# A change to a kernel

A Trainium2 kernel in Tile for eight cores. Each change is traced through the code before it is run; then its result is given, and at the end why.

## The inputs

From the reference program:

~~~python
D_MODEL = 1024
BATCH = 1
SEQ = 512
DEPTH = 2
GRID_W = 64
CTX_LEN = 256
HEAD_DIM = 64
BLOCK = 128
EPS = 1e-6
ROPE_THETA = 10000.0
NEG_INF = -1e30
A_HEADS = 4
A_KV_HEADS = 2
WINDOW = 128
B_HEADS = 4
B_Q_RANK = 192
B_KV_RANK = 128
B_NOPE = 64
B_ROPE = 32
B_V = 64
C_HEADS = 4
C_QK = 32
C_V = 64
D_HEADS = 4
D_KV_HEADS = 2
N_EXPERTS = 16
CAPACITY_FACTOR = 2
D_EXPERT = 1024
A_COLS = A_HEADS * HEAD_DIM + 2 * A_KV_HEADS * HEAD_DIM
B_COLS = B_Q_RANK + B_KV_RANK + B_ROPE
C_COLS = 4 * C_HEADS * C_QK + C_HEADS * C_V
D_COLS = D_HEADS * HEAD_DIM + 2 * D_KV_HEADS * HEAD_DIM
IN_COLS = A_COLS + B_COLS + C_COLS + D_COLS
COL_SPLITS = (A_COLS, A_COLS + B_COLS, A_COLS + B_COLS + C_COLS)
MIX_WIDTH = A_HEADS * HEAD_DIM + B_HEADS * B_V + C_HEADS * C_V + D_HEADS * HEAD_DIM
kernel_name = "hybrid_parallel_heads_diffusion_block"
_drawn_inputs = setup_float32
def setup_float32(seed: int = 0) -> dict:
    key = jax.random.key(0)
    ks = jax.random.split(key, 24)
    D, L = D_MODEL, DEPTH
    def nrm(i, shape, s):
        return jax.random.normal(ks[i], shape, jnp.float32) * s
    def gain(i, shape):
        return 1.0 + nrm(i, shape, 0.02)
    return {
        "x": nrm(0, (BATCH, SEQ, D), 1.0),
        "c": nrm(1, (BATCH, D), 1.0),
        "ctx": nrm(2, (BATCH, CTX_LEN, D), 1.0),
        "c_ctx": nrm(3, (D,), 1.0),
        "w_mod": nrm(4, (L, D, 6 * D), 0.5 * D ** -0.5),
        "b_mod": nrm(5, (L, 6 * D), 0.02),
        "g_attn": gain(6, (L, D)),
        "g_ffn": gain(7, (L, D)),
        "w_in": nrm(8, (L, D, IN_COLS), D ** -0.5),
        "a_sink": nrm(9, (L, A_HEADS), 0.5),
        "b_q_norm": gain(10, (L, B_Q_RANK)),
        "b_w_uq": nrm(11, (L, B_Q_RANK, B_HEADS * (B_NOPE + B_ROPE)), B_Q_RANK ** -0.5),
        "b_kv_norm": gain(12, (L, B_KV_RANK)),
        "b_w_ukv": nrm(13, (L, B_KV_RANK, B_HEADS * (B_NOPE + B_V)), B_KV_RANK ** -0.5),
        "c_lambda": nrm(14, (L, 4, C_QK), 0.1),
        "c_subln": gain(15, (L, C_V)),
        "d_q_norm": gain(16, (L, HEAD_DIM)),
        "d_k_norm": gain(17, (L, HEAD_DIM)),
        "w_out": nrm(18, (L, MIX_WIDTH, D), MIX_WIDTH ** -0.5),
        "w_router": nrm(19, (L, D, N_EXPERTS), D ** -0.5),
        "w_gate": nrm(20, (L, N_EXPERTS, D, D_EXPERT), D ** -0.5),
        "w_up": nrm(21, (L, N_EXPERTS, D, D_EXPERT), D ** -0.5),
        "w_down": nrm(22, (L, N_EXPERTS, D_EXPERT, D), D_EXPERT ** -0.5),
        "g_final": gain(23, (D,)),
    }
def setup_float32(seed=0):
    import zlib
    import numpy as np
    out = dict(_drawn_inputs(seed))
    spreads = {}
    factors = {'g_attn': 8.0,
     'g_ffn': 5.832,
     'a_sink': 8.0,
     'b_q_norm': 8.0,
     'b_w_uq': 2.691,
     'b_kv_norm': 8.0,
     'c_lambda': 2.997,
     'c_subln': 8.0,
     'd_q_norm': 8.0,
     'd_k_norm': 8.0,
     'g_final': 2.905}
    for name, (base, spread) in spreads.items():
        noise = np.random.default_rng([zlib.crc32(name.encode()), seed]).standard_normal(out[name].shape)
        drawn = base * np.exp(spread * noise) if base else spread * noise
        out[name] = __import__('jax').numpy.asarray(drawn.astype(out[name].dtype))
    for name, factor in factors.items():
        out[name] = (out[name] * factor).astype(out[name].dtype)
    return out
def setup_inputs():
    return {k: jnp.asarray(v).astype(jnp.bfloat16) for k, v in setup_float32(0).items()}
~~~

## The kernel

This version passes the check below. Parts that the changes do not touch are left out, as marked.

~~~python
import math
import ml_dtypes
import numpy as np
import concourse.bass as bass
from concourse import mybir
C8 = ("core_a", "core_b", "hbm")
G8 = [list(range(8))]
BF, F16, F32 = mybir.dt.bfloat16, mybir.dt.float16, mybir.dt.float32
ALU, ACTF, AX = mybir.AluOpType, mybir.ActivationFunctionType, mybir.AxisListType
P, D, T, NLAT, NCTX = 128, 1024, 96, 64, 32
EPS = 1e-6
DEPTH = 2
CHUNKS_COL = (0, 1, 3, 4)
NKB = 13
NVH = 12
VW = 129
def input_shard_spec():
    return {
        "x": (None, C8, None),
        "ctx": (None, C8, None),
        "c": (None, C8),
        "c_ctx": (C8,),
        "w_mod": (None, C8, None),
        "w_gate": (None, C8, None, None),
        "w_up": (None, C8, None, None),
        "w_down": (None, C8, None, None),
    }
# ... lines 28 to 60 left out
def kernel(tc, ins, outs):
    nc = tc.nc
    V, S, PE, PL, SY = nc.vector, nc.scalar, nc.tensor, nc.gpsimd, nc.sync
    def bc(ap, shape, *axes):
        for a in axes:
            ap = ap.unsqueeze(a)
        return ap.to_broadcast(shape)
# ... lines 68 to 76 left out
    iota_np = np.tile(np.arange(64, dtype=np.float32)[None] - 1000.0, (P, 1))
    iota_d = nc.inline_tensor(iota_np, name="iotam")
    def pool(name, bufs=1, **kw):
        return tc.tile_pool(name=name, bufs=bufs, **kw)
    with pool("const") as cst, pool("wslot", 5) as wsl, pool("wfix") as wfx, pool("small", 2) as sm:
        psum = {}
        class Banks:
            def __init__(self, name, pairs, singles, proj=0):
                self.cm = pool(name, space=bass.MemoryType.PSUM)
                self.n = (pairs, singles, proj)
            def __enter__(self):
                psum["p"], psum["n"] = self.cm.__enter__(), self.n
            def __exit__(self, *a):
                self.cm.__exit__(*a)
        def big():
            return psum["p"].tile([P, 1024], F32, name="big", tag="big", bufs=psum["n"][0])
        def one(shape=None, dt=F32):
            return psum["p"].tile(shape or [P, 512], dt, name="one", tag="one", bufs=psum["n"][1])
        def pjt():
            return psum["p"].tile([P, 512], F32, name="pj", tag="pj", bufs=psum["n"][2])
        def gate(dst, ev):
            PL.tensor_copy(dst, ev)
        pid = SY.partition_id()
        ccb = cst.tile([P, 2], BF, name="ccb")
        SY.dma_start(out=ccb[:, 0:1], in_=ins["c"][:, :].rearrange("a p -> p a"))
        SY.dma_start(out=ccb[:, 1:2], in_=ins["c_ctx"][:].unsqueeze(1))
        wm = [wsl.tile([P, 8192], BF, name="wslot") for _ in range(2)]
        xin = wm[0][0:T, 6144:7168]
        SY.dma_start(out=xin[0:64, :], in_=ins["x"][0])
        SY.dma_start(out=xin[64:96, :], in_=ins["ctx"][0])
        SY.dma_start(out=wm[0][:, 0:2048], in_=ins["w_mod"][0, :, 0:2048])
        c16 = cst.tile([P, 3 * P], BF, name="c16")
        SY.dma_start(out=c16[:], in_=cst16_d[:, :])
        identb, trib, onesb = c16[:, 0:P], c16[:, P:2 * P], c16[:, 2 * P:3 * P]
        id32 = cst.tile([P, P], F32, name="id32")
        SY.dma_start(out=id32[:], in_=id32_d[:, :])
        rows = cst.tile([P, P], BF, name="rows")
# ... lines 114 to 116 left out
        rows2 = cst.tile([8, P], BF, name="rows2")
        def win_src(l):
            return ins["w_in"][l].rearrange("(k p) c -> p k c", p=P)
        def load_bd(l):
            wbc = wfx.tile([P, 8, 1120], BF, name="wbc")
            return [wbc, None]
        def load_ad():
            return wsl.tile([P, 8, 1024], BF, name="wslot")
        def dma_b(w, l):
            SY.dma_start(out=w[0][:, :, 0:352], in_=win_src(l)[:, :, 512:864])
        def dma_d(w, l):
            SY.dma_start(out=w[1][:, :, 512:1024], in_=win_src(l)[:, :, 1632:2144])
        def dma_a(w, l):
            SY.dma_start(out=w[1][:, :, 0:512], in_=win_src(l)[:, :, 0:512])
        def dma_c(w, l):
            SY.dma_start(out=w[0][:, :, 352:864], in_=win_src(l)[:, :, 864:1376])
            SY.dma_start(out=w[0][:, :, 864:1120], in_=win_src(l)[:, :, 1376:1632])
        def load_b(l):
            uq = wfx.tile([P, 2, 384], BF, name="uq")
            SY.dma_start(out=uq[:, 0, :], in_=ins["b_w_uq"][l, 0:128])
            SY.dma_start(out=uq[0:64, 1, :], in_=ins["b_w_uq"][l, 128:192])
            ukv = wfx.tile([P, 512], BF, name="ukv")
            SY.dma_start(out=ukv[:], in_=ins["b_w_ukv"][l])
            return uq, ukv
        def load_wout(l, ev=None):
            w = wfx.tile([P, 8, D], BF, name="wout")
            s = ins["w_out"][l].rearrange("(k p) c -> p k c", p=P)
            for q in range(4):
                if ev is not None:
                    gate(w[:, 2 * q, 0:1], ev)
                SY.dma_start(out=w[:, 2 * q:2 * q + 2, :], in_=s[:, 2 * q:2 * q + 2, :])
            return w
        def load_exp(l, i, ev=None):
            e, nm = divmod(i, 3)
            w = wsl.tile([P, 8, D], BF, name="wslot")
            s = ins[("w_gate", "w_up", "w_down")[nm]][l, e].rearrange("(k p) c -> p k c", p=P)
            for q in range(4):
                if ev is not None:
                    gate(w[:, 2 * q, 0:1], ev)
                SY.dma_start(out=w[:, 2 * q:2 * q + 2, :], in_=s[:, 2 * q:2 * q + 2, :])
            return w
        rope = cst.tile([T, 96], F32, name="rope")
        SY.dma_start(out=rope[:], in_=rope_d[bass.ds(pid * T, T), :])
        bn_b = cst.tile([T, 2, 320], BF, name="bn_b")
        SY.dma_start(out=bn_b[:, :, 0:192], in_=ins["b_q_norm"][:, :].partition_broadcast(T))
        SY.dma_start(out=bn_b[:, :, 192:320], in_=ins["b_kv_norm"][:, :].partition_broadcast(T))
        win = load_bd(0)
        win[1] = load_ad()
# ... lines 165 to 167 left out
        dn_b = cst.tile([T, 2, 2, 64], BF, name="dn_b")
# ... lines 169 to 171 left out
        ones32 = cst.tile([P, P], F32, name="ones32")
        V.memset(ones32[:], 1.0)
        mhalf = cst.tile([P, 8], F32, name="mhalf")
        V.memset(mhalf[:], -0.5)
        NS = (64, 32)
        qA = [cst.tile([P, 2, 4, n], F16, name="qA%d" % n) for n in NS]
        qD = [cst.tile([P, 2, 4, n], F16, name="qD%d" % n) for n in NS]
        qB = [cst.tile([P, 2, 4, n], F16, name="qB%d" % n) for n in NS]
        qC = [cst.tile([P, 2, 4, 2, n], F16, name="qC%d" % n) for n in NS]
        qR = [cst.tile([T, 4, n], F16, name="qR%d" % n) for n in NS]
        for q in qC:
            PL.memset(q[:], 0.0)
        cols = cst.tile([P, P], F32, name="cols")
        mods = cst.tile([P, 2, 48, 2], F32, name="mods")
        xT = cst.tile([P, 8, T], F32, name="xT")
        cc4 = cst.tile([P, 4], BF, name="cc4")
        ident16 = cst.tile([P, P], F16, name="ident16")
        dn, sub = dn_b, cst.tile([T, 2, 64], F32, name="sub")
        neglam = cst.tile([T, 2], F32, name="neglam")
        wr = cst.tile([P, 2, 8, 16], F32, name="wr")
        wrm = cst.tile([P, 2, 2, 8, 16], F32, name="wrm")
        rbias = cst.tile([T, 2, 16], F32, name="rbias")
        snk = cst.tile([P, 2, 3], F32, name="snk")
        nsnk = cst.tile([P, 2, 3], F32, name="nsnk")
        maskS = cst.tile([P, 512], BF, name="maskS")
        maskT = cst.tile([P, 512], BF, name="maskT")
        iotam = cst.tile([P, 64], F32, name="iotam")
        cols2 = cst.tile([P, 8], F32, name="cols2")
        lam_init = [0.8 - 0.6 * math.exp(-0.3 * l) for l in range(2)]
        def mod_mm(dst, jobs):
            pt = one()
            for n, (w, c0) in enumerate(jobs):
                PE.matmul(pt[:, 4 * n:4 * n + 4], lhsT=w[:, c0:c0 + 128], rhs=cc4[:], start=True, stop=True)
            V.tensor_reduce(dst, pt[:, 0:4 * len(jobs)].rearrange("p (n h c) -> p n c h", h=2, c=2), AX.X, ALU.add)
        def gains(l, which):
            sc = mods[:, l, 8 + 24 * which:16 + 24 * which, :]
            g = cols[:, 16 * which + 8 * l:16 * which + 8 * l + 8]
            V.scalar_tensor_tensor(sc, sc, 1.0, bc(g, [P, 8, 2], 2), ALU.add, ALU.mult)
        def allgather_mod(dst, mine):
            with tc.collective(replica_groups=G8, shared_outs=[dst[:]], sems=1) as cc:
                inc = cc.remote_dma_broadcast_einops(dst[:], mine[:].rearrange("p a b -> p (a b)"), remote_sem=cc.sems[0], repeat="R p f -> S p R f")
                cc.wait_inc(cc.sems[0], inc, acquire=[dst[:]])
        def late_small():
            rb = wm[1][:, 6144:6400].rearrange("p (l k e) -> p l k e", l=2, k=8)
            SY.dma_start(out=rb, in_=ins["w_router"][:, :, :].rearrange("l (k p) e -> p l k e", p=P))
            PL.tensor_copy(wr[:], rb)
            SY.dma_start(out=rows2[:], in_=ins["g_final"][:].rearrange("(a b) -> a b", b=P))
            SY.dma_start(out=maskS[:], in_=ms_d[bass.ds(pid * P, P), :])
            SY.dma_start(out=maskT[:], in_=mt_d[bass.ds(pid * P, P), :])
            SY.dma_start(out=iotam[:], in_=iota_d[:, :])
            sub_b = wm[1][0:T, 6656:6784].rearrange("p (a b) -> p a b", a=2)
            lam_b = wm[1][0:T, 6400:6656].rearrange("p (a b c) -> p a b c", a=2, b=4)
            snk_b = wm[1][:, 6784:6792]
            SY.dma_start(out=snk_b, in_=ins["a_sink"][:, :].rearrange("a b -> (a b)").partition_broadcast(P))
            SY.dma_start(out=sub_b, in_=ins["c_subln"][:, :].partition_broadcast(T))
            SY.dma_start(out=lam_b, in_=ins["c_lambda"][:, :, :].partition_broadcast(T))
            lt = cst.tile([T, 2, 2, 32], F32, name="lt")
            lv = lam_b.rearrange("p l (a b) c -> p l a b c", b=2)
            PL.tensor_tensor(lt[:], lv[:, :, :, 0, :], lv[:, :, :, 1, :], ALU.mult)
            ls = cst.tile([T, 2, 2], F32, name="ls")
            V.tensor_reduce(ls[:], lt[:], AX.X, ALU.add)
            S.activation(ls[:], ls[:], ACTF.Exp)
            PL.tensor_tensor(neglam[:], ls[:, :, 1], ls[:, :, 0], ALU.subtract)
            for l in range(2):
                PL.tensor_scalar(neglam[:, l:l + 1], neglam[:, l:l + 1], -lam_init[l], 1.0, ALU.add, ALU.mult)
                PL.tensor_scalar(sub[:, l], sub_b[:, l], 1.0 - lam_init[l], 1.0, ALU.mult, ALU.mult)
            sv = snk_b.rearrange("p (l k j) -> p l k j", l=2, k=2)
            for j in range(2):
                PL.tensor_copy(snk[64 * j:64 * j + 64, :, 0:2], sv[64 * j:64 * j + 64, :, :, j])
            for kv in range(2):
                for j in range(2):
                    p0 = 64 * kv + 32 * j
                    PL.tensor_copy(snk[p0:p0 + 32, :, 2:3], sv[p0:p0 + 32, :, kv, j:j + 1])
            PL.tensor_scalar(nsnk[:], snk[:], -8.0, 1.0, ALU.mult, ALU.mult)
        def rsqrt_(t, v, scale, bias):
            u = sm.tile([t.shape[0], t.free_size()], F32, name="rsu%d" % t.free_size(), bufs=2)
            V.tensor_scalar(u[:], v, scale, bias, ALU.mult, ALU.add)
            PL.tensor_tensor(t, u[:], mhalf[0:t.shape[0], 0:t.free_size()], ALU.pow)
        def ssq_mm(pt, sq, w):
            for k in range(8):
                PE.matmul(pt[0:w, 0:1], lhsT=sq[:, k, 0:w], rhs=ones32[:, 0:1], start=(k == 0), stop=(k == 7))
        def inv_rms(w, actp):
            sq = actp.tile([P, 8, T], F32, name="sq")
            pt = one()
            for z in (0, 4):
                S.activation(sq[:, z:z + 4, 0:w], xT[:, z:z + 4, 0:w], ACTF.Square)
            ssq_mm(pt, sq, w)
            rc = actp.tile([T, 1], F32, name="rc")
            rsqrt_(rc[0:w], pt[0:w, 0:1], 1.0 / D, EPS)
            return rc
        def residual(po, l, g0, d0, n, w, actp):
            pv_ = po[:, 0:128 * n].rearrange("p (n c) -> p n c", c=128)
            for sg in range(2 if w == T else 1):
                a, b = ((0, 64), (64, 96))[sg]
                tmp = actp.tile([P, n, b - a], F32, name="tmp%d" % sg, bufs=2)
                V.tensor_tensor(tmp[:], pv_[:, :, a:b], bc(mods[:, l, g0 + d0:g0 + d0 + n, sg], [P, n, b - a], 2), ALU.mult)
                (PL if sg else V).tensor_tensor(xT[:, d0:d0 + n, a:b], xT[:, d0:d0 + n, a:b], tmp[:], ALU.add)
        def split(hi, lo, src):
            S.copy(hi, src)
            V.tensor_tensor(lo, src, hi, ALU.subtract)
        scale = {"A": 0.125, "D": 0.125, "B": 96.0 ** -0.5, "C": 32.0 ** -0.5}
        KB = {"B": (0, 0), "D": (0, 5), "A": (1, 0), "C": (1, 2)}
        VB = {"B": (0, 0), "D": (0, 4), "A": (1, 0), "C": (1, 2)}
        NK = (7, 6)
        for l in range(DEPTH):
# ... lines 277 to 281 left out
            with pool("attn%d" % l) as at:
                hh = at.tile([P, 8, T], F16, name="hh")
                hl = at.tile([P, 8, T], F16, name="hl")
                banks = Banks("psq%d" % l, 0, 4, 4)
                banks.__enter__()
                with pool("norm%d" % l) as nm_:
                    if l == 0:
                        ccs = nm_.tile([P, 2], F32, name="ccs")
# ... lines 290 to 295 left out
                        mp0 = nm_.tile([P, 16, 2], F32, name="mp0")
                        ma0 = nm_.tile([P, 8, 32], F32, name="ma0")
# ... lines 298 to 308 left out
                    if l == 0:
                        sqr = nm_.tile([T, D], F32, name="sqr")
                        rc0 = nm_.tile([T, 1], F32, name="rc0")
                        S.activation(sqr[:], xin, ACTF.Square, accum_out=rc0[:])
                        rc = nm_.tile([T, 1], F32, name="rc")
# ... lines 314 to 316 left out
                    dgn = nm_.tile([T, T], F32, name="dgn")
# ... lines 318 to 334 left out
                    xg_ = nm_.tile([P, 8, T], F32, name="xg_")
                    h32 = nm_.tile([P, 8, T], F32, name="h32")
# ... lines 337 to 344 left out
                with pool("kv%d" % l) as kvt:
                    kT = [kvt.tile([P, NK[x], 8, T], F16, name="kT%d" % x) for x in range(2)]
                    vg = [kvt.tile([P, 6, 6 * VW], F16, name="vg%d" % x) for x in range(2)]
                    ksend1 = kvt.tile([P, NK[1], T], F16, name="ksend1")
                    vsend1 = kvt.tile([T, 6, VW], F16, name="vsend1")
                    with pool("proj%d" % l) as pj:
                        def proj(dst, wt, c0, n):
                            i = 0
                            for hx in (hh, hl):
                                for k in range(8):
                                    PE.matmul(dst, lhsT=hx[:, k, :], rhs=wt[:, k, c0:c0 + n], start=(i == 0), stop=(i == 15))
                                    i += 1
                        ksend = [pj.tile([P, NK[0], T], F16, name="ksend0"), ksend1]
                        vsend = [pj.tile([T, 6, VW], F16, name="vsend0"), vsend1]
# ... lines 359 to 361 left out
                        def vput(kind, src, n):
                            x, h0 = VB[kind]
                            S.copy(vsend[x][:, h0:h0 + n, 0:64], src)
                            V.tensor_tensor(vsend[x][:, h0:h0 + n, 65:129], src, vsend[x][:, h0:h0 + n, 0:64], ALU.subtract)
                        def do_rope(dst1, dst2, src, cos, sin, H, half):
                            t1 = pj.tile([T, 512], F32, name="rt1", tag="rt1", bufs=2)
                            t2 = pj.tile([T, 512], F32, name="rt2", tag="rt2", bufs=1)
                            a = t1[:, 0:H * 2 * half].rearrange("p (h s d) -> p h s d", h=H, s=2)
                            b = t2[:, 0:H * 2 * half].rearrange("p (h s d) -> p h s d", h=H, s=2)
                            V.tensor_tensor(a, src, bc(cos, [T, H, 2, half], 1, 1), ALU.mult)
                            V.tensor_tensor(b, src, bc(sin, [T, H, 2, half], 1, 1), ALU.mult)
                            PL.tensor_tensor(dst1, a[:, :, 0], b[:, :, 1], ALU.subtract)
                            PL.tensor_tensor(dst2, b[:, :, 0], a[:, :, 1], ALU.add)
                        def place(kind, qf, kf, qt, d):
                            nq, nk = qf.shape[1], kf.shape[1]
                            x, kb = KB[kind]
                            krow = pj.tile([T, nk, 2, d], F16, name="krow%d" % (nk * d), bufs=2 if nk == 2 else 1)
                            S.copy(krow[:, :, 0], kf)
                            V.tensor_tensor(krow[:, :, 1], kf, krow[:, :, 0], ALU.subtract)
                            qrow = pj.tile([T, 2, nq, 2, d], F16, name="qrow", tag="qrow", bufs=2)
# ... lines 382 to 394 left out
                            for sg in range(ns):
                                a, b = ((0, 64), (64, 96))[sg]
                                eng = (S.copy, V.tensor_copy)[sg] if not last else V.tensor_copy
                                if kind == "C":
                                    for ab in range(2):
                                        r = slice(64 * ab, 64 * ab + 64)
                                        eng = V.tensor_copy if ab else S.copy
                                        for hl_ in range(2):
                                            eng(qt[sg][r, hl_, :, ab, :], pq[r, hl_, :, a:b])
                                else:
                                    eng(qt[sg][:], pq[:, :, :, a:b])
                        def exchange(x):
                            with tc.collective(replica_groups=G8, shared_outs=[kT[x][:], vg[x][:]], sems=2) as cc:
                                i1 = cc.remote_dma_broadcast_einops(kT[x][:], ksend[x][:], remote_sem=cc.sems[0], repeat="R p a c -> S p a R c")
                                i2 = cc.remote_dma_broadcast_einops(vg[x][:], vsend[x][:].rearrange("p h d -> p (h d)"), remote_sem=cc.sems[1],
                                                                    repeat="R (t i) c -> S (R i) t c", sizes={"t": 6, "i": 16})
                                cc.wait_inc(cc.sems[0], i1, acquire=[kT[x][:]])
                                cc.wait_inc(cc.sems[1], i2, acquire=[vg[x][:]])
                        pB = pjt()
                        proj(pB[0:T, 0:352], wbc, 0, 352)
                        junk = pj.tile([T, 384], F32, name="junk", tag="bd", bufs=2)
                        bl = pj.tile([T, 384], F32, name="bl", tag="bd", bufs=2)
                        bs = pj.tile([T, 2], F32, name="bs")
                        S.activation(junk[:, 0:192], pB[0:T, 0:192], ACTF.Square, accum_out=bs[:, 0:1], scale=(128.0 / 192.0) ** 0.5)
                        S.activation(junk[:, 192:320], pB[0:T, 192:320], ACTF.Square, accum_out=bs[:, 1:2])
                        rsqrt_(bs[:], bs[:], 1.0 / 128, EPS)
                        V.scalar_tensor_tensor(bl[:, 0:192], pB[0:T, 0:192], bs[:, 0:1], bn_b[:, l, 0:192], ALU.mult, ALU.mult)
                        V.scalar_tensor_tensor(bl[:, 192:320], pB[0:T, 192:320], bs[:, 1:2], bn_b[:, l, 192:320], ALU.mult, ALU.mult)
                        lr = pj.tile([T, 2, 320], F16, name="lr")
# ... lines 424 to 428 left out
                        lT = pj.tile([P, 2, 3, T], F16, name="lT")
                        S.copy(lT[:, :, 0::2], pt[:, :, 0::2, 0:T])
                        V.tensor_copy(lT[0:64, :, 1], pt[0:64, :, 1, 0:T])
                        kr = pj.tile([T, 32], F32, name="kr")
# ... lines 433 to 445 left out
                        qr = pj.tile([T, 4, 2, 16], F32, name="qr")
                        do_rope(qr[:, :, 0], qr[:, :, 1], pqv[:, :, 64:96].rearrange("p h (s d) -> p h s d", s=2), cos32, sin32, 4, 16)
                        place("B", pqv[:, :, 0:64], pkvv[:, :, 0], qB, 64)
                        rst = pj.tile([T, 5, 3, 32], F16, name="rst")
# ... lines 450 to 457 left out
                        for h in range(5):
                            PE.transpose(ptr[0:T, h, 0:T], rst[:, h].rearrange("p a b -> p (a b)"), ident16[0:T, 0:T])
                        S.copy(ksend[0][0:T, 4].rearrange("p (i t) -> p t i", t=6), ptr[0:T, 4, 0:T].rearrange("p (t i) -> p t i", t=6))
                        for sg in range(ns):
                            a, b = ((0, 64), (64, 96))[sg]
# ... lines 463 to 465 left out
                        dsq = pj.tile([T, 6, 64], F32, name="dsq", tag="bd", bufs=2)
                        pDv = pD[0:T, 0:384].rearrange("p (h d) -> p h d", d=64)
                        S.activation(dsq[:], pDv, ACTF.Square)
                        ds_ = pj.tile([T, 6], F32, name="ds_")
                        V.tensor_reduce(ds_[:], dsq[:], AX.X, ALU.add)
                        rsqrt_(ds_[:], ds_[:], 1.0 / 64, EPS)
                        dnr = pj.tile([T, 6, 64], F32, name="dnr", tag="bd", bufs=2)
                        V.tensor_tensor(dnr[:], pDv, bc(ds_[:], [T, 6, 64], 2), ALU.mult)
                        PL.tensor_tensor(dnr[:, 0:4], dnr[:, 0:4], bc(dn[:, 0, l, :], [T, 4, 64], 1), ALU.mult)
                        PL.tensor_tensor(dnr[:, 4:6], dnr[:, 4:6], bc(dn[:, 1, l, :], [T, 2, 64], 1), ALU.mult)
                        vput("D", pD[0:T, 384:512].rearrange("p (h d) -> p h d", d=64), 2)
                        def qk64(kind, src, qt):
                            ro = pj.tile([T, 6, 2, 32], F32, name="ro", tag="rrow", bufs=1)
                            do_rope(ro[:, :, 0], ro[:, :, 1], src, cos64, sin64, 6, 32)
                            rv_ = ro[:].rearrange("p h s d -> p h (s d)")
                            place(kind, rv_[:, 0:4], rv_[:, 4:6], qt, 64)
                        qk64("D", dnr[:].rearrange("p h (s d) -> p h s d", s=2), qD)
                        exchange(0)
                        pA = pjt()
                        proj(pA[0:T, :], wad, 0, 512)
                        vput("A", pA[0:T, 384:512].rearrange("p (h d) -> p h d", d=64), 2)
                        qk64("A", pA[0:T, 0:384].rearrange("p (h s d) -> p h s d", h=6, s=2), qA)
                        pC = pjt()
                        proj(pC[0:T, :], wbc, 352, 512)
                        pCv = pjt()
                        proj(pCv[0:T, 0:256], wbc, 864, 256)
                        rc = pj.tile([T, 16, 2, 16], F32, name="rc", tag="rrow", bufs=1)
                        do_rope(rc[:, :, 0], rc[:, :, 1], pC[0:T, :].rearrange("p (h s d) -> p h s d", h=16, s=2), cos32, sin32, 16, 16)
                        vput("C", pCv[0:T, 0:256].rearrange("p (h d) -> p h d", d=64), 4)
                        rcv = rc[:].rearrange("p h s d -> p h (s d)")
                        place("C", rcv[:, 0:8], rcv[:, 8:16], qC, 32)
                        exchange(1)
                        if l == 0:
                            late_small()
                            mp1 = at.tile([P, 80, 2], F32, name="mp1")
                            mod_mm(mp1[:], [(wm[0], 128 * j) for j in range(16, 48)] + [(wm[1], 128 * j) for j in range(48)])
                    banks.__exit__(None, None, None)
                    with pool("sdp%d" % l) as ap_, Banks("psa%d" % l, 3, 2):
                        om = ap_.tile([T, D], F32, name="om")
                        oc = ap_.tile([T, 4, 2, 64], F32, name="oc")
                        if l == 0:
                            ma1 = ap_.tile([P, 8, 160], F32, name="ma1")
                            allgather_mod(ma1, mp1)
                        ev = kT[1][:, 5, 7, 0:1]
                        if l == 0:
                            wo = load_wout(0, ev)
                            wexp = [load_exp(0, i, ev) for i in range(5)]
                        else:
                            wexp += [load_exp(1, i, ev) for i in range(2, 5)]
                        kTm = [kT[x][:].rearrange("p a r (i t) -> p a (r i) t", t=6) for x in range(2)]
                        vgv = [vg[x][:].rearrange("p t (h d) -> p t h d", d=VW) for x in range(2)]
                        def flat(ap):
                            return ap.rearrange("p b c -> p (b c)")
                        def scores(kind, g, lat):
# ... lines 520 to 522 left out
                            if kind in "AD":
                                qt = (qA if kind == "A" else qD)[sg_]
                                for kv in ([g] if lat else [0, 1]):
                                    r = slice(0, 128) if lat else slice(64 * kv, 64 * kv + 64)
                                    subs.append((r, [(kb + kv, P, flat(qt[:, s, 2 * kv:2 * kv + 2])) for s in (0, 1)], 1))
                                vh = [g] if lat else [0, 1]
                            elif kind == "C":
                                for i, h in enumerate([g] if lat else [2 * g, 2 * g + 1]):
                                    r = slice(0, 128) if lat else slice(64 * i, 64 * i + 64)
                                    subs.append((r, [(kb + h, P, flat(qC[sg_][:, s, h])) for s in (0, 1)], 1))
                                vh = [g] if lat else [2 * g, 2 * g + 1]
                            else:
                                hs = [2 * g, 2 * g + 1] if lat else range(4)
                                n = NS[sg_]
                                for i, h in enumerate(hs):
                                    subs.append((slice(n * i, n * i + n), [(4, T, qR[sg_][:, h]), (kb + h, P, qB[sg_][:, 0, h]), (kb + h, P, qB[sg_][:, 1, h])], 2))
                                vh = list(hs)
                            vh = [VB[kind][1] + v for v in vh]
                            st = big()
                            parts = [(0, 512, slice(0, 4)), (512, 768, slice(4, 6))] if lat else [(0, 256, slice(4, 6))]
                            for c0, c1, ts in parts:
                                msk = kind == "A" and lat and c0 == 0
                                for r, ops, nh in subs:
                                    for i, (b, n, q) in enumerate(ops[:nh]):
                                        PE.matmul(st[r, c0:c1], lhsT=q, rhs=kTm[x][0:n, b, :, ts], start=(i == 0), stop=(i == nh - 1 and not msk))
                                if msk:
                                    PE.matmul(st[:, c0:c1], lhsT=identb, rhs=maskS[:], start=False, stop=True)
                            nm = ap_.tile([P, 1], F32, name="nm", bufs=3)
# ... lines 551 to 553 left out
                            if kind == "A":
                                V.tensor_tensor(nm[:], nm[:], nsnk[:, l, sidx:sidx + 1], ALU.min)
                                nmb = ap_.tile([P, 1], BF, name="nmb", bufs=3)
                                V.tensor_copy(nmb[:], nm[:])
                                se = ap_.tile([P, 1], F32, name="se", bufs=4)
                                S.activation(se[:], nmb[:], ACTF.Exp, bias=snk[:, l, sidx:sidx + 1], scale=scale[kind])
                            dg = ap_.tile([P, P], BF, name="dg", bufs=3)
                            V.tensor_scalar(dg[:], identb, nm[:], None, ALU.mult)
                            return kind, g, lat, x, subs, vh, se, dg
                        def probs(kind, g, lat, x, subs, vh, se, dg):
                            nkt = range(6) if lat else range(4, 6)
                            n = len(nkt)
                            sT = big()
                            pT = ap_.tile([P, 6, P], F16, name="pT", bufs=2)
                            wide = [(0, 4), (4, 6)] if lat else [(0, 2)]
                            for a, b in wide:
                                PE.matmul(sT[:, 128 * a:128 * b], lhsT=onesb, rhs=bc(dg[:], [P, b - a, P], 1), start=True, stop=False, skip_group_check=True)
                                if kind == "A" and lat and a == 0:
                                    PE.matmul(sT[:, 0:512], lhsT=identb, rhs=maskT[:], start=False, stop=False, skip_group_check=True)
                            for ti, t in enumerate(nkt):
                                for r, ops, _ in subs:
                                    for i, (b, nr, q) in enumerate(ops):
                                        PE.matmul(sT[:, 128 * ti + r.start:128 * ti + r.stop], lhsT=kTm[x][0:nr, b, :, t], rhs=q, start=False,
                                                  stop=(i == len(ops) - 1), skip_group_check=True)
                            S.activation(pT[:, 0:n].rearrange("p a b -> p (a b)"), sT[:, 0:128 * n], ACTF.Exp, scale=scale[kind])
                            return pT
                        def values(kind, g, lat, x, subs, vh, se, dg, pT):
                            nkt = range(6) if lat else range(4, 6)
                            n = len(nkt)
                            nv = len(vh)
                            rd = ap_.tile([P, 4], F32, name="rd", bufs=3)
                            os_ = ap_.tile([P, 4, 64], F32, name="os", bufs=2)
                            for v0 in range(0, nv, 2):
                                v1 = min(nv, v0 + 2)
                                po = one()
                                pov = po[:, 0:(v1 - v0) * VW].rearrange("p (h d) -> p h d", d=VW)
                                for ti, t in enumerate(nkt):
                                    PE.matmul(pov, lhsT=pT[:, ti, :], rhs=vgv[x][:, t, vh[v0]:vh[v0] + v1 - v0, :], start=(ti == 0), stop=(ti == n - 1))
                                if kind == "A":
                                    V.tensor_scalar(rd[:, v0:v1], pov[:, :, 64], se[:], None, ALU.add)
                                    V.reciprocal(rd[:, v0:v1], rd[:, v0:v1])
                                else:
                                    V.reciprocal(rd[:, v0:v1], pov[:, :, 64])
                                pvs = ap_.tile([P, 2, VW], F32, name="pvs", bufs=2)
                                S.copy(pvs[:, 0:v1 - v0], pov)
                                PL.tensor_tensor(os_[:, v0:v1], pvs[:, 0:v1 - v0, 0:64], pvs[:, 0:v1 - v0, 65:129], ALU.add)
                            ncombo = 2 if lat else 4
                            rw = 64 if lat else 32
                            for c in range(ncombo):
                                if lat:
                                    vb = c if kind == "B" else 0
                                else:
                                    vb = c if kind == "B" else c // 2
                                hidx = (2 * g + c) if lat else ((4 * g + c) if kind == "C" else c)
                                p0 = rw * c
                                d0 = slice(0, 64) if lat else slice(64, 96)
                                if kind == "C":
                                    dst = oc[d0, hidx // 2, hidx % 2, :]
                                else:
                                    m0 = {"A": 0, "B": 256, "D": 768}[kind] + 64 * hidx
                                    dst = om[d0, m0:m0 + 64]
                                PL.tensor_scalar(dst, os_[p0:p0 + rw, vb, :], rd[p0:p0 + rw, vb:vb + 1], 1.0, ALU.mult, ALU.mult)
                        def differ():
                            cd = ap_.tile([T, 4, 64], F32, name="cd", tag="pvs", bufs=2)
                            V.scalar_tensor_tensor(cd[0:w], oc[0:w, :, 1], neglam[0:w, l:l + 1], oc[0:w, :, 0], ALU.mult, ALU.add)
                            cq = ap_.tile([T, 4, 64], F32, name="cq", tag="pvs", bufs=2)
                            S.activation(cq[0:w], cd[0:w], ACTF.Square)
                            cs = ap_.tile([T, 4], F32, name="cs")
                            V.tensor_reduce(cs[0:w], cq[0:w], AX.X, ALU.add)
                            rsqrt_(cs[0:w], cs[0:w], 1.0 / 64, EPS)
                            V.tensor_tensor(cd[0:w], cd[0:w], bc(sub[0:w, l, :], [w, 4, 64], 1), ALU.mult)
                            V.tensor_tensor(om[0:w, 512:768].rearrange("p (h d) -> p h d", d=64), cd[0:w], bc(cs[0:w], [w, 4, 64], 2), ALU.mult)
                        mh = ap_.tile([P, 8, T], F16, name="mh")
                        ml = ap_.tile([P, 8, T], F16, name="ml")
                        def collect(c0):
                            pt = one([P, 2, P], F32)
                            for i in range(2):
                                PE.transpose(pt[:, i, 0:w], om[0:w, 128 * (c0 + i):128 * (c0 + i) + 128], id32[0:w, 0:w])
                            split(mh[:, c0:c0 + 2, 0:w], ml[:, c0:c0 + 2, 0:w], pt[:, :, 0:w])
                        units = []
                        for kind, nl, nc_ in (("B", 2, 1), ("D", 2, 1), ("C", 4, 2), ("A", 2, 1)):
                            units += [(kind, g, True) for g in range(nl)]
                            if not last:
                                units += [(kind, g, False) for g in range(nc_)]
                            units += [kind]
                        real = [u for u in units if not isinstance(u, str)]
                        tail = {}
                        for i, u in enumerate(units):
                            if isinstance(u, str):
                                tail[real.index(units[i - 1])] = u
                        A_, B_ = {}, {}
                        nu = len(real)
                        for i in range(nu + 2):
                            if i < nu:
                                A_[i] = scores(*real[i])
                            if 1 <= i <= nu:
                                B_[i - 1] = probs(*A_[i - 1])
                            if i >= 2:
                                values(*A_[i - 2], B_[i - 2])
                                kind = tail.get(i - 2)
                                if kind == "C":
                                    differ()
                                if kind:
                                    collect({"A": 0, "B": 2, "C": 4, "D": 6}[kind])
                        if l == 0:
                            V.tensor_reduce(mods[:, 0, 16:48, :].rearrange("p a b -> p (a b)"), ma1[:, :, 0:64].rearrange("p r f -> p f r"), AX.X, ALU.add)
                            V.tensor_reduce(mods[:, 1].rearrange("p a b -> p (a b)"), ma1[:, :, 64:160].rearrange("p r f -> p f r"), AX.X, ALU.add)
                            V.tensor_tensor(mods[:, 0, 16:48, :], mods[:, 0, 16:48, :], bc(cols[:, 48:80], [P, 32, 2], 2), ALU.add)
                            V.tensor_tensor(mods[:, 1], mods[:, 1], bc(cols[:, 80:128], [P, 48, 2], 2), ALU.add)
                            gains(0, 1)
                            gains(1, 0)
                            gains(1, 1)
                            pt = one()
                            for ll in range(2):
                                for sg, (a, b) in enumerate(((0, 64), (64, 96))):
                                    PL.tensor_tensor(wrm[:, ll, sg], wr[:, ll], bc(mods[:, ll, 32:40, sg], [P, 8, 16], 2), ALU.mult)
                                    for k in range(8):
                                        PE.matmul(pt[a:b, 16 * ll:16 * ll + 16], lhsT=mods[:, ll, 24 + k, sg:sg + 1].to_broadcast([P, b - a]), rhs=wr[:, ll, k, :],
                                                  start=(k == 0), stop=(k == 7))
                            V.tensor_copy(rbias[:], pt[0:T, 0:32].rearrange("p (l e) -> p l e", l=2))
                        for z in range(4):
                            po = one()
                            for dc in range(2):
                                dcc = 2 * z + dc
                                i = 0
                                for k in (2, 3, 6, 7, 4, 5, 0, 1):
                                    for mx in (mh, ml):
                                        PE.matmul(po[:, 128 * dc:128 * dc + w], lhsT=wo[:, k, 128 * dcc:128 * dcc + 128], rhs=mx[:, k, 0:w], start=(i == 0), stop=(i == 15))
                                        i += 1
                            residual(po, l, 16, 2 * z, 2, w, ap_)
            nt = 4 if last else 6
            with pool("ffn%d" % l) as ff, Banks("psf%d" % l, 2, 4):
                oneh = ff.tile([P, 6, 2, T], F16, name="oneh")
                sgat = ff.tile([P, 6, 2, T], F16, name="sgat")
# ... lines 688 to 695 left out
                lg = ff.tile([T, 16], F32, name="lg")
                V.scalar_tensor_tensor(lg[0:w], pl_[0:w, 0:16], rc[0:w], rbias[0:w, l], ALU.mult, ALU.add)
                pt = big()
                for k in range(8):
                    PE.transpose(pt[0:w, 128 * k:128 * k + 128], xT[:, k, 0:w], id32[:])
                xs = ff.tile([T, D], F16, name="xs")
                S.activation(xs[0:w, 0:512], pt[0:w, 0:512], ACTF.Copy, scale=rc[0:w])
                V.tensor_scalar(xs[0:w, 512:1024], pt[0:w, 512:1024], rc[0:w], None, ALU.mult)
                rm = ff.tile([T, 1], F32, name="rm")
                V.tensor_reduce(rm[0:w], lg[0:w], AX.X, ALU.max, negate=True)
                af = ff.tile([T, 16], F32, name="af")
                rsum = ff.tile([T, 1], F32, name="rsum")
                S.activation(af[0:w], lg[0:w], ACTF.Exp, bias=rm[0:w], accum_out=rsum[0:w])
                V.reciprocal(rsum[0:w], rsum[0:w])
                V.tensor_scalar(af[0:w], af[0:w], rsum[0:w], None, ALU.mult)
                ag = ff.tile([P, nt, 2], F32, name="ag")
# ... lines 712 to 714 left out
                xg = ff.tile([P, nt, D], F16, name="xg", tag="xgsc")
                with tc.collective(replica_groups=G8, shared_outs=[xg[:]], sems=1) as cc:
                    inc = cc.remote_dma_broadcast_einops(xg[:], xs[0:w], remote_sem=cc.sems[0], repeat="R (t i) c -> S (R i) t c", sizes={"t": nt, "i": 16})
                    cc.wait_inc(cc.sems[0], inc, acquire=[xg[:]])
                if not last:
                    ev = ag[:, 0, 0:1]
                    win = load_bd(1)
                    gate(win[0][:, 0, 0:1], ev)
                    gate(win[0][:, 0, 352:353], ev)
                    gate(win[0][:, 0, 864:865], ev)
                    dma_b(win, 1)
                    wb = load_b(1)
                    dma_c(win, 1)
                    wo = load_wout(1, ev)
                rank = ff.tile([P, nt, 2], F32, name="rank")
                rj = ff.tile([P, 512], F32, name="rj")
                rk = ff.tile([P, 512], F32, name="rk")
                nag = ff.tile([P, nt], F32, name="nag")
                V.tensor_scalar(nag[:], ag[:, :, 1], -1.0, None, ALU.mult)
                for e in range(2):
# ... lines 735 to 737 left out
                    for t in range(nt):
                        a, b = (0, 512) if t < 4 else (512, 768)
                        if e == 0:
                            V.tensor_scalar(rj[:, 0:b - a], pt[:, a:b], ag[:, t, e:e + 1], None, ALU.is_gt, ALU.add, accum_out=rank[:, t, e:e + 1])
                        else:
                            S.activation(rk[:, 0:b - a], pt[:, a:b], ACTF.Sign, bias=nag[:, t:t + 1], accum_out=rank[:, t, e:e + 1])
                msk = ff.tile([P, nt, 2], BF, name="msk")
                V.tensor_scalar(msk[:, 0:4, 0], rank[:, 0:4, 0], 64.0, None, ALU.is_lt)
                V.tensor_scalar(msk[:, 0:4, 1], rank[:, 0:4, 1], -384.0, None, ALU.is_lt)
                if not last:
                    V.tensor_scalar(msk[:, 4:6, 0], rank[:, 4:6, 0], 32.0, None, ALU.is_lt)
                    V.tensor_scalar(msk[:, 4:6, 1], rank[:, 4:6, 1], -192.0, None, ALU.is_lt)
# ... lines 750 to 753 left out
                for i, (t0, a, b) in enumerate(before):
                    PE.matmul(pcv[:, a:b], lhsT=onesb, rhs=bc(msk[:, t0], [P, b - a, 2], 1), start=False, stop=(i == len(before) - 1), skip_group_check=True)
                slot = ff.tile([P, nt, 2], F32, name="slot")
                V.scalar_tensor_tensor(slot[:], msk[:], -1000.0, pcv, ALU.mult, ALU.add)
                sg4 = ff.tile([P, nt, 2], F32, name="sg4")
                V.tensor_scalar(sg4[:], ag[:], 16.0, None, ALU.mult)
# ... lines 760 to 764 left out
                xe = ff.tile([P, 8, 2, T], F16, name="xe")
# ... lines 766 to 783 left out
                sgT = ff.tile([T, 2, nt, P], F16, name="sgT")
# ... lines 785 to 789 left out
                ys = ff.tile([T, 2, D], F16, name="ys")
                hids = []
                for e in range(2):
                    wg, wu = wexp[3 * e:3 * e + 2]
                    hid = ff.tile([P, 8, T], F16, name="hid", bufs=2)
                    hids.append(hid)
                    for z in range(2):
# ... lines 797 to 804 left out
                        sg = ff.tile([P, 4, T], F32, name="sg", bufs=2)
# ... lines 806 to 814 left out
                sc_ = ff.tile([P, nt, D], F16, name="sc_", tag="xgsc")
                rv = [ff.tile([w, 8, 512], F16, name="rv%d" % h) for h in range(2)]
# ... lines 817 to 841 left out
        with pool("fin") as fn, Banks("psz", 1, 2):
# ... lines 843 to 846 left out
            xn = fn.tile([P, 8, NLAT], F32, name="xn")
# ... lines 848 to 851 left out
            fo = fn.tile([NLAT, D], BF, name="fo")
            S.activation(fo[:, 0:512], pt[0:64, 0:512], ACTF.Copy, scale=rc[0:64])
            V.tensor_scalar(fo[:, 512:1024], pt[0:64, 512:1024], rc[0:64], None, ALU.mult)
            fa = fn.tile([NLAT, 8, D], BF, name="fa")
# ... lines 856 to 860 left out
~~~

## The check

Each version is built for the chip and then run in the instruction-level simulator with its race detector on. The run must end, and the outputs must be finite and agree with the reference within bounds. A version can fail by a data race, a semaphore race, a deadlock, NaN or inf, wrong values, a read of memory that it has not written, or a refusal by the build. The simulator fills memory that was never written with NaN and refuses most reads of bytes that still belong to an earlier tile. Tile gives a tile its slot at its first write; tiles of one tag take their slots in the order in which the code first writes them, while other ready work may be reordered; a deadlock over slots is found when the kernel is built.

## Change 1, to the kernel above

~~~diff
--- before.py
+++ after.py
@@ -141,18 +141,18 @@
         def load_wout(l, ev=None):
             w = wfx.tile([P, 8, D], BF, name="wout")
             s = ins["w_out"][l].rearrange("(k p) c -> p k c", p=P)
+            if ev is not None:
+                gate(w[:, 0:8:2, 0:1], bc(ev, [P, 4, 1], 1))
             for q in range(4):
-                if ev is not None:
-                    gate(w[:, 2 * q, 0:1], ev)
                 SY.dma_start(out=w[:, 2 * q:2 * q + 2, :], in_=s[:, 2 * q:2 * q + 2, :])
             return w
         def load_exp(l, i, ev=None):
             e, nm = divmod(i, 3)
             w = wsl.tile([P, 8, D], BF, name="wslot")
             s = ins[("w_gate", "w_up", "w_down")[nm]][l, e].rearrange("(k p) c -> p k c", p=P)
+            if ev is not None:
+                gate(w[:, 0:8:2, 0:1], bc(ev, [P, 4, 1], 1))
             for q in range(4):
-                if ev is not None:
-                    gate(w[:, 2 * q, 0:1], ev)
                 SY.dma_start(out=w[:, 2 * q:2 * q + 2, :], in_=s[:, 2 * q:2 * q + 2, :])
             return w
         rope = cst.tile([T, 96], F32, name="rope")
@@ -489,6 +489,9 @@
                         proj(pC[0:T, :], wbc, 352, 512)
                         pCv = pjt()
                         proj(pCv[0:T, 0:256], wbc, 864, 256)
+                        if l == 0:
+                            mp1 = at.tile([P, 80, 2], F32, name="mp1")
+                            mod_mm(mp1[:], [(wm[0], 128 * j) for j in range(16, 48)] + [(wm[1], 128 * j) for j in range(48)])
                         rc = pj.tile([T, 16, 2, 16], F32, name="rc", tag="rrow", bufs=1)
                         do_rope(rc[:, :, 0], rc[:, :, 1], pC[0:T, :].rearrange("p (h s d) -> p h s d", h=16, s=2), cos32, sin32, 16, 16)
                         vput("C", pCv[0:T, 0:256].rearrange("p (h d) -> p h d", d=64), 4)
@@ -497,8 +500,6 @@
                         exchange(1)
                         if l == 0:
                             late_small()
-                            mp1 = at.tile([P, 80, 2], F32, name="mp1")
-                            mod_mm(mp1[:], [(wm[0], 128 * j) for j in range(16, 48)] + [(wm[1], 128 * j) for j in range(48)])
                     banks.__exit__(None, None, None)
                     with pool("sdp%d" % l) as ap_, Banks("psa%d" % l, 3, 2):
                         om = ap_.tile([T, D], F32, name="om")
@@ -583,6 +584,7 @@
                             nv = len(vh)
                             rd = ap_.tile([P, 4], F32, name="rd", bufs=3)
                             os_ = ap_.tile([P, 4, 64], F32, name="os", bufs=2)
+                            povs = []
                             for v0 in range(0, nv, 2):
                                 v1 = min(nv, v0 + 2)
                                 po = one()
@@ -594,9 +596,9 @@
                                     V.reciprocal(rd[:, v0:v1], rd[:, v0:v1])
                                 else:
                                     V.reciprocal(rd[:, v0:v1], pov[:, :, 64])
-                                pvs = ap_.tile([P, 2, VW], F32, name="pvs", bufs=2)
-                                S.copy(pvs[:, 0:v1 - v0], pov)
-                                PL.tensor_tensor(os_[:, v0:v1], pvs[:, 0:v1 - v0, 0:64], pvs[:, 0:v1 - v0, 65:129], ALU.add)
+                                for v in range(v0, v1):
+                                    S.activation(os_[:, v], pov[:, v - v0, 65:129], ACTF.Copy, scale=rd[:, v:v + 1])
+                                povs.append(pov)
                             ncombo = 2 if lat else 4
                             rw = 64 if lat else 32
                             for c in range(ncombo):
@@ -612,11 +614,11 @@
                                 else:
                                     m0 = {"A": 0, "B": 256, "D": 768}[kind] + 64 * hidx
                                     dst = om[d0, m0:m0 + 64]
-                                PL.tensor_scalar(dst, os_[p0:p0 + rw, vb, :], rd[p0:p0 + rw, vb:vb + 1], 1.0, ALU.mult, ALU.mult)
+                                V.scalar_tensor_tensor(dst, povs[vb // 2][p0:p0 + rw, vb % 2, 0:64], rd[p0:p0 + rw, vb:vb + 1], os_[p0:p0 + rw, vb, :], ALU.mult, ALU.add)
                         def differ():
-                            cd = ap_.tile([T, 4, 64], F32, name="cd", tag="pvs", bufs=2)
+                            cd = ap_.tile([T, 4, 64], F32, name="cd", tag="cd", bufs=2)
                             V.scalar_tensor_tensor(cd[0:w], oc[0:w, :, 1], neglam[0:w, l:l + 1], oc[0:w, :, 0], ALU.mult, ALU.add)
-                            cq = ap_.tile([T, 4, 64], F32, name="cq", tag="pvs", bufs=2)
+                            cq = ap_.tile([T, 4, 64], F32, name="cq", tag="cd", bufs=2)
                             S.activation(cq[0:w], cd[0:w], ACTF.Square)
                             cs = ap_.tile([T, 4], F32, name="cs")
                             V.tensor_reduce(cs[0:w], cq[0:w], AX.X, ALU.add)
@@ -650,11 +652,14 @@
                                 B_[i - 1] = probs(*A_[i - 1])
                             if i >= 2:
                                 values(*A_[i - 2], B_[i - 2])
-                                kind = tail.get(i - 2)
-                                if kind == "C":
+                                if tail.get(i - 2) == "C":
                                     differ()
-                                if kind:
-                                    collect({"A": 0, "B": 2, "C": 4, "D": 6}[kind])
+                                if i - 2 == nu - 1:
+                                    due = [j for j in tail if j > i - 5]
+                                else:
+                                    due = [i - 5] if i - 5 in tail else []
+                                for j in due:
+                                    collect({"A": 0, "B": 2, "C": 4, "D": 6}[tail[j]])
                         if l == 0:
                             V.tensor_reduce(mods[:, 0, 16:48, :].rearrange("p a b -> p (a b)"), ma1[:, :, 0:64].rearrange("p r f -> p f r"), AX.X, ALU.add)
                             V.tensor_reduce(mods[:, 1].rearrange("p a b -> p (a b)"), ma1[:, :, 64:160].rearrange("p r f -> p f r"), AX.X, ALU.add)
~~~

### Trace

1. The hunks, in order.
   - (a) `load_wout` and `load_exp`: four gate copies become one strided copy into `w[:, 0:8:2, 0:1]`, with `ev` broadcast to [P, 4, 1].
   - (b) `mp1` and its `mod_mm` move ahead of C's rope, `exchange(1)` and `late_small`. They touch a `one` bank of `psq0`, `wm` and pool `at`.
   - (c) `values`: `pvs` and the Pool add go. ScalarE writes `os_` = low part times `rd`, and `povs` keeps the PSUM views.
   - (d) The combine becomes a VectorE `scalar_tensor_tensor` reading PSUM, `rd` and `os_`.
   - (e) `differ`: `cd` and `cq` move from tag `pvs` to tag `cd`, bufs 2.
   - (f) The `collect` calls are delayed by three units through `due`.

2. Hunk (a). `ev = kT[1][:, 5, 7, 0:1]` is [P, 1]; `unsqueeze(1)` gives [P, 1, 1], broadcast to [P, 4, 1]. The target takes k = 0, 2, 4, 6, also [P, 4, 1]. With `ag[:, 0, 0:1]` the shapes are the same. Does each DMA still follow a gate? Quarter q writes k = 2q and 2q+1, so it overwrites element (2q, 0), which the copy wrote. All four DMAs therefore keep a write-after-write dependency. Source and target are SBUF, so GpSimd may do the copy. Closed by the overlap at k = 2q.

3. Hunk (b). The jobs read `wm[0]` columns 2048 to 6143 and `wm[1]` columns 0 to 6143. Could the move pass a load of those bytes? Between the new place and the old one stand the C rope, `vput`, `place`, `exchange(1)` and `late_small`. Of the printed ones, only `late_small` touches `wm`, from column 6144 of `wm[1]` up, which is disjoint. The body of `place` is partly left out, but its arguments carry no `wm`, and the other w_mod loads are in unprinted lines. There are 80 jobs of 4 columns, or 320 fp32, inside one 2 KiB bank. The `one` tag has four slots in `psq0`. `mp1` is still made in `at`, before `allgather_mod(ma1, mp1)`. Nothing printed breaks here.

4. Hunk (c), operands. `S.activation(os_[:, v], pov[:, v - v0, 65:129], ACTF.Copy, scale=rd[:, v:v + 1])` has [P, 64] on both sides and a per-partition scale. The Trainium skill's ScalarE page allows pointer scales and a PSUM source. VectorE writes `rd[:, v0:v1]` just before, in the same trip, for A after the add of `se`. The value is low·rd, and hunk (d) adds high·rd, which equals (high + low)·rd as before.

5. Hunk (c), slots. Does keeping `povs` exhaust `one`? `psa` gives `one` two slots. For B with `lat` False, `vh` has four entries, so v0 = 0 and 2: two tiles are live until the combine. For every other unit nv is 1 or 2, hence one tile. In the B context unit, po0 takes a slot and po1 the other; their readers need only `rd`, `os_` and `om`, never a third `one`. The next `one` is first written after those reads in code order, and scores and probs use `big`. No cycle arises.

6. Hunk (d), indices and engine rules. `lat` B: c = 0, 1 gives vb = 0, 1, `povs[0]`, p0 = 0, 64. Context B: c = 0..3 gives vb = 0..3, `povs[0]`, `povs[0]`, `povs[1]`, `povs[1]`, with p0 = 0, 32, 64, 96. Context C: vb = c // 2 is at most 1, with nv = 2. All are in range. One tensor input is PSUM and one is SBUF, within the limit of one PSUM tensor input. The SBUF inputs `rd` and `os_` both start at p0, so the quadrant fault of two unlike SBUF inputs does not arise. Output starts are 0 or 64, on quadrant boundaries. The accesses to the `po` bank by PE, ScalarE and VectorE are on tracked tiles and are ordered by Tile. Closed.

7. Hunk (e). `cd` and `cq` are 1024 bytes each in two slots of their own, where `pvs` was 1032 bytes. `cs` and `om` are untouched, and growth is nil.

8. Hunk (f), layer 0, where `last` must be false because the context units and `w == T` are in play. Real units: B 2+1, D 2+1, C 4+2, A 2+1, so nu = 15. The tail keys are 2 (B), 5 (D), 11 (C) and 14 (A). The loop runs i = 0..16. Does each key come up exactly once?
   - i = 7: i − 5 = 2, so B is collected, columns 2 and 3.
   - i = 10: i − 5 = 5, so D is collected.
   - i = 16: i − 2 = 14 = nu − 1, so the first branch runs, `due = [j for j in tail if j > i - 5]`, with i − 5 = 11. Key 14 passes. Key 11 fails `11 > 11`.
   - C's ordinary trip is also i = 16, where the `else` branch that would accept `i - 5` is not taken. No earlier trip has i − 5 = 11.

   So `collect(4)` is never called in layer 0.

9. Layer 1, with `last`: units are B 2, D 2, C 4, A 2, so nu = 10 and the keys are 1, 3, 7, 9. At i = 6 B, at i = 8 D. At i = 11, i − 2 = 9 and the threshold is j > 6, so 7 and 9 are both collected. Only layer 0 loses a key.

10. What the missing call leaves. `collect(4)` is the only writer of `mh[:, 4:6]` and `ml[:, 4:6]`; the other calls fill 2:4, 6:8 and 0:2. The output projection loops `for k in (2, 3, 6, 7, 4, 5, 0, 1)` and reads `mx[:, k, 0:w]` for both. So at z = 0, dc = 0, the matmul with k = 4 reads 96 columns of `mh` that this tile never wrote. No memset of `mh` or `ml` is printed, and both are created fresh in `sdp0`.

11. How would that show? `sdp0` opens after `proj0` has closed, with `kv0` still open, so its bytes can be those that `ksend0`, `rt1` and other projection tiles held. A read there meets bytes of an earlier tile and is refused. If the place was never used, it is unwritten memory filled with NaN. The tiles are partly written, so they do get slots and the build has no visible slot cycle. Both outcomes begin as a read of unwritten or foreign bytes.

12. Weighing. Hunks (a) to (e) close on the printed lines. Hunk (f) drops C's transposes in layer 0 on every schedule, and the first failing access is the k = 4 matmul. The expected failure is a read of memory not written by its tile, with NaN in the residual as the less likely first report.

Verdict before the run: it reads memory that it has not written, or goes out of bounds (chance of passing: 3 in 100).

### Result

The version read memory that it had not written, or went out of bounds.

~~~text
concourse.bass_interp.WorkerFailure: Worker process crashed during simulation: 1 (exit code 1), 2 (exit code 1), 3 (exit code 1), 4 (exit code 1), 5 (exit code 1), 6 (exit code 1), 7 (exit code 1), 8 (exit code 1)
Worker 1 raised RuntimeError: Attempt to read data for sbuf tensor mh_742 (id: 114) accessed memory that's potentially conflicting with
- rt1_477 (line 367, id: 93)
(The other workers' errors are in this exception's `raised`, and on stderr.)
~~~

## Trying a fix

Steps 8 and 10 found it: the refused read of `mh_742`, in bytes earlier held by `rt1_477`, is the projection's read of C's columns 4 and 5 in layer 0. The strict `j > i - 5` loses key 11 at i = 16. The repair must admit equality there.

~~~diff
--- before.py
+++ after.py
@@ -656,5 +656,5 @@
                                     differ()
                                 if i - 2 == nu - 1:
-                                    due = [j for j in tail if j > i - 5]
+                                    due = [j for j in tail if j >= i - 5]
                                 else:
                                     due = [i - 5] if i - 5 in tail else []
~~~

In layer 0 the last trip now collects keys 11 and 14; in layer 1 the threshold 6 still gives 7 and 9. Every key is collected once, so `mh` and `ml` are filled before the projection. The two closing calls each use one `one` tile in turn, with two slots present, and add no SBUF. What remains is a second fault hidden in the PSUM combine or in the moved `mod_mm`, which the printed lines do not suggest. Chance of passing: 90 in 100.

The patched version passed the check.

The run confirms that admitting key 11 on the last trip is enough for the check; the patched version was not run on a chip. The patch cures the fault and gives up neither the delay of the `collect` calls nor any other part of the change. An `if` beside the flush that also takes `i - 5` would serve as well. Hunks (a) to (e) passed only together, so none is proven alone.

## Why change 1 failed

The refusal is the check's own: a tile gets its slot at its first write, but bytes in it that nothing has yet written for that tile may still belong to an earlier tile, and most reads of them, this matmul's included, are refused. Before the change, `collect` ran in the same trip as its kind's last `values`, so no flush condition could lose a key and all eight column blocks of `mh` and `ml` were written before the output projection.

A chip would be harmed: by the code, stale bytes would stand in for head group C's output in layer 0's projection, giving wrong values (not run).

The trace in hindsight. The trace's forecast was right. Step 8 decided it, by running `due` to i = 16 and testing the key that lies exactly on the threshold; steps 10 and 11 carried the lost call to the read, and step 11 named `rt1` among the possible earlier owners. The result settles step 11's doubt between NaN and an earlier tile's bytes. Steps 8, 9 and 10 hold. Step 3 leaned on unprinted w_mod loads and the partly unprinted `place`; the patched version keeps that move and passes.

To carry over. When calls in a software-pipelined loop are delayed and the last trip flushes the rest, list every key with the trip that handles it, testing the key that falls due exactly on the flush trip, for each layer's unit count.
